# A change to a kernel

A Trainium2 kernel in raw Bass. Each change is traced through the code before it is run; then its result is given, and at the end why.

## The inputs

From the reference program:

~~~python
D_MODEL = 1024
BATCH = 1
SEQ = 2048
DEPTH = 2
EPS = 1e-6
GLA_HEADS = 4
GLA_DK = 64
GLA_DV = 128
GLA_GATE_RANK = 16
GLA_TAU = 16.0
GLA_CHUNK = 64
GLA_WIDTH = GLA_HEADS * GLA_DV
MLA_HEADS = 4
MLA_Q_RANK = 256
MLA_KV_RANK = 128
MLA_NOPE = 128
MLA_ROPE = 64
MLA_V = 128
MLA_QBLOCK = 128
MLA_WIDTH = MLA_HEADS * MLA_V
ROPE_THETA = 10000.0
SG_GROUPS = 8
SG_WIDTH = 2 * D_MODEL
SG_CHUNK = 128
N_EVEN = (DEPTH + 1) // 2
N_ODD = DEPTH // 2
EVEN_SPLITS = (GLA_HEADS * GLA_DK, GLA_HEADS * GLA_DK, GLA_WIDTH, GLA_GATE_RANK, GLA_GATE_RANK, GLA_WIDTH,
               MLA_Q_RANK, MLA_KV_RANK, MLA_ROPE, MLA_WIDTH)
EVEN_IN = sum(EVEN_SPLITS)
ODD_IN = 3 * SG_WIDTH
kernel_name = "hybrid_gla_mla_gmlp_encoder"
_drawn_inputs = setup_inputs
def setup_inputs(seed: int = 0) -> dict:
    key = jax.random.key(seed)
    ks = jax.random.split(key, 32)
    nrm = lambda k, shape, s: jax.random.normal(k, shape, jnp.float32) * s
    gain = lambda k, shape: 1.0 + nrm(k, shape, 0.02)
    D = D_MODEL
    x = nrm(ks[0], (BATCH, SEQ, D), 1.0)
    c = nrm(ks[1], (BATCH, D), 1.0)
    positions = jnp.arange(SEQ, dtype=jnp.int32)[None, :] + jax.random.randint(ks[2], (BATCH, 1), 0, 1024, jnp.int32)
    return {
        "x": x,
        "c": c,
        "positions": positions,
        "w_mod": nrm(ks[3], (DEPTH, D, 3 * D), 0.5 * D ** -0.5),
        "b_mod": nrm(ks[4], (DEPTH, 3 * D), 0.1),
        "g_pre": gain(ks[5], (DEPTH, D)),
        "g_post": gain(ks[6], (DEPTH, D)),
        "w_in_e": nrm(ks[7], (N_EVEN, D, EVEN_IN), D ** -0.5),
        "gla_w_gate_f": nrm(ks[8], (N_EVEN, GLA_GATE_RANK, GLA_HEADS * GLA_DK), GLA_GATE_RANK ** -0.5),
        "gla_b_gate_f": nrm(ks[9], (N_EVEN, GLA_HEADS * GLA_DK), 0.5),
        "gla_w_gate_b": nrm(ks[10], (N_EVEN, GLA_GATE_RANK, GLA_HEADS * GLA_DK), GLA_GATE_RANK ** -0.5),
        "gla_b_gate_b": nrm(ks[11], (N_EVEN, GLA_HEADS * GLA_DK), 0.5),
        "gla_g_norm": gain(ks[12], (N_EVEN, GLA_DV)),
        "mla_g_q": gain(ks[13], (N_EVEN, MLA_Q_RANK)),
        "mla_w_uq": nrm(ks[14], (N_EVEN, MLA_Q_RANK, MLA_HEADS * (MLA_NOPE + MLA_ROPE)), MLA_Q_RANK ** -0.5),
        "mla_g_kv": gain(ks[15], (N_EVEN, MLA_KV_RANK)),
        "mla_w_ukv": nrm(ks[16], (N_EVEN, MLA_KV_RANK, MLA_HEADS * (MLA_NOPE + MLA_V)), MLA_KV_RANK ** -0.5),
        "w_out_e": nrm(ks[17], (N_EVEN, GLA_WIDTH + MLA_WIDTH, D), (GLA_WIDTH + MLA_WIDTH) ** -0.5),
        "w_in_o": nrm(ks[18], (N_ODD, D, ODD_IN), D ** -0.5),
        "sg_g_norm": gain(ks[19], (N_ODD, SG_WIDTH)),
        "sg_b_norm": nrm(ks[20], (N_ODD, SG_WIDTH), 0.02),
        "sg_w_s": nrm(ks[21], (N_ODD, SG_GROUPS, SG_CHUNK, SG_CHUNK), SG_CHUNK ** -0.5),
        "sg_b_s": 1.0 + nrm(ks[22], (N_ODD, SG_GROUPS, SG_CHUNK), 0.1),
        "w_out_o": nrm(ks[23], (N_ODD, SG_WIDTH, D), SG_WIDTH ** -0.5),
    }
def setup_inputs(seed=0):
    import zlib
    import numpy as np
    out = dict(_drawn_inputs(seed))
    spreads = {}
    factors = {'g_pre': 3.381,
     'g_post': 6.079,
     'gla_g_norm': 8.0,
     'mla_g_q': 8.0,
     'mla_g_kv': 8.0,
     'sg_g_norm': 8.0,
     'sg_b_norm': 8.0,
     'sg_b_s': 2.708}
    for name, (base, spread) in spreads.items():
        noise = np.random.default_rng([zlib.crc32(name.encode()), seed]).standard_normal(out[name].shape)
        drawn = base * np.exp(spread * noise) if base else spread * noise
        out[name] = __import__('jax').numpy.asarray(drawn.astype(out[name].dtype))
    for name, factor in factors.items():
        out[name] = (out[name] * factor).astype(out[name].dtype)
    return out
~~~

## The kernel

This version passes the check below. Parts that the changes do not touch are left out, as marked.

~~~python
from contextlib import ExitStack
import numpy as np
import concourse.bass as bass
from concourse import mybir
F32 = mybir.dt.float32
F32R = mybir.dt.float32r
I32 = mybir.dt.int32
ALU = mybir.AluOpType
ACT = mybir.ActivationFunctionType
AX = mybir.AxisListType.X
ds = bass.ds
P = 128
D = 1024
S = 2048
KD = D // P
NT = S // P
NB = S // 512
EPS = 1e-6
TAU = 16.0
# ... lines 20 to 35 left out
C_SLOT = {**{T_GK + n: C_KQ + n for n in range(4)}, **{T_GV + n: C_V + n for n in range(4)},
# ... lines 37 to 42 left out
def emit(nc, a, out):
# ... lines 44 to 56 left out
    with ExitStack() as ctx:
        def sem(name):
            return ctx.enter_context(nc.semaphore(name))
        def at(name, off, shape, dt=F32):
            return nc.alloc_sbuf_tensor_at(name, shape, dt, offset=off)
        K = 1024
# ... lines 63 to 116 left out
        def gate_rows(sp):
            for l in range(2):
                sp.dma_start(gate[:, l, :], a["gpost"][l:l + 1, :].broadcast_to([P, D])).then_inc(s_gp, 16)
# ... lines 120 to 158 left out
        def norm_load(sp, l, groups):
            src = a["x"] if l == 0 else x1
            for g in groups:
# ... lines 162 to 169 left out
                dst = xt[:, g % 2, :, :] if l == 0 else (xt4 if g == 4 else xt5)[:, :, :]
                sp.dma_start(dst, src[q * 512:(q + 1) * 512, :].rearrange("(t p) d -> p t d", p=P)
# ... lines 172 to 184 left out
        def h_block(m):
            return (m % 8, slice((m // 8 % 4) * 512, (m // 8 % 4 + 1) * 512))
# ... lines 187 to 190 left out
        def norm_act(act, m):
# ... lines 192 to 194 left out
            if k % 2 == 0:
# ... lines 196 to 198 left out
                act.activation(nt(l)[:, m % 4, :], PS[:, h_bank(m), :], ACT.Identity, bias=mod_b[:, l, k:k + 1],
                               scale=mod_a[:, l, k:k + 1]).then_inc(s_h32[0], 1)
                act.activation(hTh[:, k, b], PS[:, h_bank(m), :], ACT.Identity, bias=mod_b[:, l, k:k + 1],
                               scale=mod_a[:, l, k:k + 1]).then_inc(s_hh, 1)
# ... lines 203 to 205 left out
        def norm_pool_front(pool, g):
            for p in range(2):
                c = slice(32 + 4 * (g % 2) + 2 * p, 34 + 4 * (g % 2) + 2 * p)
                r = slice(40 + 4 * (g % 2) + 2 * p, 42 + 4 * (g % 2) + 2 * p)
# ... lines 210 to 258 left out
        def tile_split(pool, g, h, s, w):
# ... lines 260 to 263 left out
            pool.tensor_tensor(hi, w[0][:, s, :], zero[:, 0:1].broadcast_to([P, D]), ALU.add).then_inc(s_whi, 1)
            pool.wait_ge(s_whi, g + 1)
            pool.tensor_tensor(lo, w[0][:, s, :], hi.bitcast(F32), ALU.subtract).then_inc(s_wlo, 1)
        def tile_block(pe, s, tb, bank, w, normed=None):
            b = slice(tb * 512, (tb + 1) * 512)
# ... lines 269 to 283 left out
        def proj_store(sp, j):
            g, tb = BLOCKS[j]
            sp.wait_ge(s_pev, j + 1)
            if g in C_SLOT:
                dst = chnk[4 * tb:4 * tb + 4, :, C_SLOT[g], :].rearrange("t p c -> p t c")
                sp.dma_start(dst, pev[:, j % 2, :].rearrange("p (t c) -> p t c", t=4)).then_inc(s_pst[j % 2], 16)
# ... lines 290 to 398 left out
        NG = 8
        UNITS = [(n, 2 * half + u) for n in (2, 3, 0, 1) for half in range(2) for u in range(2)]
        def gates_load(sp):
            sp.wait_ge(s_tp, 32)
            sp.wait_ge(s_hl, 32)
            for dst, src in ((gw2[:, :], a["w2"]), (gb2[:, :], a["b2"]), (ggn[:, :], a["gnorm"]),
                             (gmask[:, :], a["cst"][:, C_MASK:C_INVF])):
                sp.dma_start(dst, src).then_inc(s_gc, 16)
# ... lines 407 to 424 left out
        def gates_act(act, i):
# ... lines 426 to 428 left out
            for u in range(2):
                act.wait_ge(s_gl, 2 * i + u + 1)
                act.activation(gt1[:, u, :], PS[:, 2 + 2 * (i % 2) + u, :], ACT.Abs, bias=gb2[:, n:n + 1]).then_inc(s_ga, 1)
            act.wait_ge(s_ga, 6 * i + 2)
            act.activation(gt1[:, :, :], gt1[:, :, :], ACT.Exp, scale=-1.0).then_inc(s_ga, 2)
            act.wait_ge(s_ga, 6 * i + 4)
            act.activation(gt1[:, :, :], gt1[:, :, :], ACT.Ln, bias=1.0).then_inc(s_ga, 2)
# ... lines 436 to 494 left out
        s_las = [sem("s_las0"), sem("s_las1")]
# ... lines 496 to 513 left out
        def level_store(sp, y):
# ... lines 515 to 517 left out
            sp.dma_start(gla_a[t, :, 2 * p:2 * p + 2, :], l_att[:, p, :, :]).then_inc(s_las[p], 16)
        def level_distances(dve, y):
# ... lines 520 to 525 left out
            for l, w in enumerate(LEVELS):
# ... lines 527 to 533 left out
                dve.tensor_tensor(x[:, :, :, 0, :], mid0.unsqueeze(3).broadcast_to([P, 2, n, w]), fe[:, :, :, 0, :], ALU.subtract
                                  ).then_inc(s_mf, 1)
                dve.tensor_tensor(x[:, :, :, 1, :], ef[:, :, :, 1, :], mid1.unsqueeze(3).broadcast_to([P, 2, n, w]), ALU.subtract
                                  ).then_inc(s_mf, 1)
        def level_exp(act, y):
            act.wait_ge(s_mf, 2 * NLV * (y + 1))
            x = xa[:, y % 2].rearrange("p d l c -> p (d l c)")
            act.activation(x, x, ACT.Exp, scale=1.0 / TAU).then_inc(s_mx, 1)
        def level_products(dve, y):
# ... lines 543 to 545 left out
            dve.tensor_tensor(xa[:, p], xa[:, p], l_kq[:, t % 2 * 2 + p].unsqueeze(2).broadcast_to([P, 2, NLV, P]), ALU.mult
                              ).then_inc(s_mq, 1)
        def level_pe(pe, y):
# ... lines 549 to 554 left out
            for l in range(NLV + 1):
                o = (l - 1) % (NLV + 1) * HB
                for b in range(2):
                    mine = slice(HB * b, HB * b + HB)
                    its = slice(HB * (1 - b), HB * (2 - b)) if l == 0 else mine
                    for h in range(2):
                        r = slice(DK * h, DK * h + DK)
# ... lines 562 to 565 left out
        def level_sums(dve, y):
# ... lines 567 to 571 left out
            dve.tensor_tensor(x, PS[:, 2 + 2 * p:4 + 2 * p, 0:NLV * HB], gmask[:, :].unsqueeze(1).broadcast_to([P, 2, NLV * HB]),
# ... lines 573 to 579 left out
            if t:
                dve.wait_ge(s_las[p], 16 * t)
            for b in range(2):
                mine = slice(HB * b, HB * b + HB)
                dve.tensor_tensor(l_att[mine, p, :, mine], x[mine, :, 0:HB], x[mine, :, 2 * HB:3 * HB], ALU.add).then_inc(s_ma, 1)
        def level_across(act, y):
            t, p = y // 2, y % 2
            act.wait_ge(s_mm, y + 1)
            if t:
                act.wait_ge(s_las[p], 16 * t)
            for b in range(2):
                mine = slice(HB * b, HB * b + HB)
# ... lines 592 to 631 left out
        def back_factors(act, n):
            act.wait_ge(s_bl[1], 16 * (n + 1))
            act.activation(et[:, :, :], et[:, :, :], ACT.Exp, scale=1.0 / TAU).then_inc(s_bx, 1)
# ... lines 635 to 672 left out
        def back_contribution(pe, n):
# ... lines 674 to 677 left out
            for h in range(GH):
                r = slice(DK * (h % 2), DK * (h % 2) + DK)
# ... lines 680 to 683 left out
        def proj_sp(sp):
# ... lines 685 to 692 left out
            proj_load(sp, 6)
            proj_store(sp, 8 + NG)
            gates_store(sp, NG - 1)
            for tp in ((0, 0), (0, 1)):
                level_fe(sp, *tp)
            level_kq(sp, 0, 0)
            level_fe(sp, 1, 0)
            for y in range(NU):
                j, n = 17 + 2 * y, y - Y_BACK
                if y and y % 2 == 0 and j // 4 + 2 < N_TILES:
                    proj_load(sp, j // 4 + 2)
                if 0 <= n < NT - 1:
                    back_store_s(sp, n)
# ... lines 706 to 712 stand in the diff
                        main_fk(sp, t)
                proj_store(sp, j)
                if y == NU - 1:
                    level_store(sp, y - 3)
                    for t in range(2):
                        main_att(sp, t)
                    main_vs(sp, 1)
                if n == -1:
                    back_load(sp, 0)
                    back_decay(sp, 0)
                if y == 0:
                    for tp in ((0, 1), (1, 0)):
                        level_kq(sp, *tp)
# ... lines 726 to 745 left out
        def proj_act(act):
# ... lines 747 to 752 left out
            for y in range(NU):
# ... lines 754 to 764 left out
                if y == NU - 1:
# ... lines 766 to 768 left out
                    main_turned(act, 0)
# ... lines 770 to 784 left out
                if y:
                    level_products(dve, y - 1)
                if n >= 0:
                    back_turned(dve, n)
                if y >= 2:
                    level_sums(dve, y - 2)
                if n == -2:
                    back_start(dve)
                if n >= -1 and n + 1 < NT:
                    back_weighted(dve, n + 1)
            level_products(dve, NU - 1)
        def proj_pool(pool):
# ... lines 797 to 803 stand in the diff
        def proj_pe(pe):
            for i in range(NG):
                proj_block(pe, 8 + i)
                if i:
                    gates_pe(pe, i - 1)
            proj_block(pe, 8 + NG)
            gates_pe(pe, NG - 1)
            for y in range(NU):
                j, n = 17 + 2 * y, y - Y_BACK
                proj_block(pe, j)
                if n >= 0:
                    back_turn(pe, n)
# ... lines 816 to 821 left out
        M0 = H0
# ... lines 823 to 844 left out
        krl = at("krl", M0 + 103 * K, [P, S], F32R)
        kr32 = at("kr32", M0 + 103 * K, [P, S])
        wqh = at("wqh", M0 + 111 * K, [P, 2, D], F32R)
        wql = at("wql", M0 + 119 * K, [P, 2, D], F32R)
        cq32 = at("cq32", M0 + 127 * K, [P, 2, S])
        cql = at("cql", M0 + 127 * K, [P, 2, S], F32R)
        cqh = at("cqh", M0 + 143 * K, [P, 2, S], F32R)
        wq = at("wq", M0 + 79 * K, [P, 2, 512])
        wqn = at("wqn", M0 + 83 * K, [P, MH, QR])
        wkn = at("wkn", M0 + 190 * K, [P, MH, KVR])
        nst = at("nst", M0 + 159 * K, [P, 2, 512])
        rst = at("rst", M0 + 163 * K, [P, 2, 512])
# ... lines 857 to 866 stand in the diff
        mturn0 = at("mturn0", M0 + 149 * K, [P, 512])
        wv = at("wv", M0 + 188 * K, [P, MH * MV])
        wvh = at("wvh", M0 + 192 * K, [P, MH * MV], F32R)
        wvl = at("wvl", M0 + 194 * K, [P, MH * MV], F32R)
        mcol = at("mcol", X0 + 69 * K + 576, [P, 8])
# ... lines 872 to 877 stand in the diff
        s_krl, E_krl = s_gst, 32 * NG
        s_krd, E_krd = s_gcum, 4 * NG
        s_pw = sem("s_pw")
        s_pkv, E_pkv = s_gmin, 4 * NG
        s_pwh = sem("s_pwh")
        s_pwl, E_pwl = s_ga, 6 * NG
        s_psq = sem("s_psq")
        s_pss = sem("s_pss")
        s_pr = sem("s_pr")
        s_prb = sem("s_prb")
        s_pn = sem("s_pn")
        s_ph = sem("s_ph")
# ... lines 890 to 893 left out
        s_qd = sem("s_qd")
# ... lines 895 to 908 left out
        s_mrb = sem("s_mrb")
        s_mor = sem("s_mor")
        s_mgz = sem("s_mgz")
        s_mst = [sem("s_mst0"), sem("s_mst1")]
        s_mzl, E_mzl = s_ll, 16 * NT
        s_mla, E_mla = s_lk, 16 * NT // 2
        s_wqr, E_wqr = s_bl[0], 32 * NT
        s_fold, E_fold = s_bl[1], 16 * NT
        def blk(tb):
            return slice(tb * 512, (tb + 1) * 512)
        Q_COL = {1: 0, 3: 1, 4: 4, 5: 6, 6: 2, 7: 5, 8: 7, 9: 3}
        Q_ORD = {n: o for o, n in enumerate(Q_COL)}
# ... lines 921 to 927 stand in the diff
            return 3 + (10 * tb + n + 1) % 3
        def lat_read(pe, g):
            tb, n = divmod(g, 10)
            if n == 0:
                pe.wait_ge(s_pr, 2 * tb + 2)
            elif n == 2:
                pe.wait_ge(s_pn, tb + 1)
            elif n in NOPE_USE:
                pe.wait_ge(s_qa, 4 * tb + NOPE_USE.index(n) + 1)
            else:
                pe.wait_ge(s_qd, 6 * tb + {4: 1, 5: 2, 7: 4, 8: 5}[n])
        def lat_load(sp, tb):
            if tb >= 2:
# ... lines 941 to 950 stand in the diff
            sp.dma_start(mcol[:, 5:6], a["gkv"]).then_inc(s_rot, 16)
        def lat_weights(sp):
            sp.dma_start(wqn[:, :, :], a["wqn"]).then_inc(s_pw, 16)
            sp.dma_start(wkn[:, :, :], a["wkn"]).then_inc(s_pw, 16)
            sp.dma_start(wq[:, :, :], a["wq"]).then_inc(s_wqr, 16)
        def rope_keys(sp, tb):
            if tb:
                sp.wait_ge(s_krl, E_krl + 80 * tb)
            for dst, to, src, n in ((kr32, 0, 0, 64), (kr32, 64, 0, 64), (krs, 0, 32, 32), (krs, 32, 0, 64), (krs, 96, 0, 32)):
                sp.dma_start(dst[to:to + n, blk(tb)], projT[T_GA, O_RKR + src:O_RKR + src + n, blk(tb)]).then_inc(s_krl, 16)
        def nope_store(act, tb, n):
            m = 4 * tb + n
            act.wait_ge(s_qa, m + 1)
            act.dma_start(q_all[:, n * S + tb * 512:n * S + (tb + 1) * 512], nst[:, n % 2, :]).then_inc(s_qn[n % 2], 16)
        def rope_store(sp, tb, r):
            sp.wait_ge(s_qd, 6 * tb + 3 * r + 3)
            for h in range(2):
# ... lines 968 to 975 stand in the diff
                lat_load(sp, 2 + t // 4)
            for r in range(2):
                if t >= 4 + r and (t - r) % 4 == 0:
                    rope_store(sp, (t - r) // 4 - 1, r)
        def fold_pe(pe):
            pe.wait_ge(s_pw, 32)
            pe.wait_ge(s_mm, NU)
            pe.wait_ge(s_mb, NU)
            for k in range(2):
                for h in range(MH):
                    mm = pe.matmul(PS[:, 3 + 2 * k, h * KVR:(h + 1) * KVR], wqn[:, h, k * P:(k + 1) * P], wkn[:, h, :],
                                   start=True, stop=True)
                mm.then_inc(s_fold, 1)
        def lat_weights_act(act):
            act.wait_ge(s_rot, 48)
            act.wait_ge(s_wqr, E_wqr + 16)
            for k in range(2):
                act.activation(wqh[:, k, 512:], wq[:, k, :], ACT.Identity, bias=zero[:, 0:1], scale=mcol[:, 3 + k:4 + k]).then_inc(s_pwh, 1)
            main_turned(act, 1)
            for k in range(2):
                act.wait_ge(s_fold, E_fold + k + 1)
                act.activation(wqh[:, k, 0:512], PS[:, 3 + 2 * k, :], ACT.Identity, bias=zero[:, 0:1], scale=mcol[:, 3 + k:4 + k]
                               ).then_inc(s_pwh, 1)
        def lat_weights_dve(dve):
            dve.wait_ge(s_rot, 48)
            for k in range(2):
                dve.wait_ge(s_pwh, k + 1)
                dve.scalar_tensor_tensor(wql[:, k, 512:], wq[:, k, :], mcol[:, 3 + k:4 + k], wqh[:, k, 512:].bitcast(F32),
                                         ALU.mult, ALU.subtract).then_inc(s_pwl, 1)
            for k in range(2):
                dve.wait_ge(s_pwh, k + 3)
                dve.scalar_tensor_tensor(wql[:, k, 0:512], PS[:, 3 + 2 * k, :], mcol[:, 3 + k:4 + k], wqh[:, k, 0:512].bitcast(F32),
                                         ALU.mult, ALU.subtract).then_inc(s_pwl, 1)
        def lat_act(act, t):
            tb, ph = t // 4, t % 4
            if ph == 0 and 1 <= tb:
                act.wait_ge(s_krd, E_krd + 4 * (tb - 1) + 3)
                act.activation(krh[:, blk(tb - 1)], kr32[:, blk(tb - 1)], ACT.Copy).then_inc(s_ph, 1)
            if t == 0:
                lat_weights_act(act)
            if ph == 0 and tb < NB:
                act.wait_ge(s_pl[tb % 2], 32 * (tb // 2 + 1))
                if tb:
                    act.wait_ge(s_pss, tb)
# ... lines 1020 to 1035 stand in the diff
            if t == 5:
                act.wait_ge(s_pkv, E_pkv + 16)
                act.activation(wvh[:, :], wv[:, :], ACT.Copy).then_inc(s_pwh, 1)
        def lat_evict(act, t):
            if 2 <= t:
                m = t - 2
                tb, n = m // 4, NOPE_USE[m % 4]
                act.wait_ge(s_qp, 8 * tb + Q_ORD[n] + 1)
                if m >= 2:
                    act.wait_ge(s_qn[m % 2], 16 * (m // 2))
                act.activation(nst[:, m % 2, :], PS[:, l_bank(tb, n), :], ACT.Copy).then_inc(s_qa, 1)
        def lat_dve(dve, t):
            tb, ph = t // 4, t % 4
            if t == 0:
                lat_weights_dve(dve)
            if ph == 0 and 1 <= tb:
                b = blk(tb - 1)
                dve.wait_ge(s_ph, 3 * tb)
                dve.tensor_tensor(krl[:, b], kr32[:, b], krh[:, b].bitcast(F32), ALU.subtract).then_inc(s_krd, 1)
            if ph == 0 and tb < NB:
                b = blk(tb)
                dve.wait_ge(s_ph, 3 * tb + 1)
                dve.wait_ge(s_psq, 2 * tb + 2)
                dve.tensor_tensor(cql[:, :, b], cq32[:, :, b], cqh[:, :, b].bitcast(F32), ALU.subtract).then_inc(s_plo, 1)
            if ph == 1 and tb < NB:
                r = slice(4 * tb, 4 * tb + 4)
                dve.wait_ge(s_pss, tb + 1)
                dve.tensor_scalar(rq2[:, 0, r], PS[:, l_bank(tb, 0), 0:4], 1.0 / QR / SM_SCALE ** 2, EPS / SM_SCALE ** 2, ALU.mult,
                                  ALU.add).then_inc(s_pr, 1)
                dve.tensor_scalar(rq2[:, 1, r], PS[:, l_bank(tb, 0), 4:8], 1.0 / KVR, EPS, ALU.mult, ALU.add).then_inc(s_pr, 1)
            if ph == 2 and tb < NB:
                dve.wait_ge(s_prb, tb + 1)
                dve.scalar_tensor_tensor(ck32[:, blk(tb)], ck32[:, blk(tb)], mcol[:, 5:6], PS[:, l_bank(tb, 2), :], ALU.mult, ALU.mult
                                         ).then_inc(s_pn, 1)
# ... lines 1070 to 1076 stand in the diff
                dve.tensor_tensor(kr32[:, b], kr32[:, b], krs[:, b], ALU.add).then_inc(s_krd, 1)
                dve.wait_ge(s_ph, 3 * tb + 2)
                dve.tensor_tensor(ckl[:, b], ck32[:, b], ckh[:, b].bitcast(F32), ALU.subtract).then_inc(s_plo, 1)
            if t == 6:
                dve.wait_ge(s_pwh, 5)
                dve.tensor_tensor(wvl[:, :], wv[:, :], wvh[:, :].bitcast(F32), ALU.subtract).then_inc(s_pwl, 1)
            if 1 <= t <= NT:
                tb, ph = lat_phase(t)
                r = ph - 3
                if r >= 0:
                    n = SWAP_USE[r]
                    dve.wait_ge(s_qp, 8 * tb + Q_ORD[n] + 1)
                    if r:
                        dve.wait_ge(s_qd, 6 * tb + 3)
                    elif tb:
                        dve.wait_ge(s_qd, 6 * tb)
                    dve.tensor_tensor(rsw[:, r, :], PS[:, l_bank(tb, n), :], sinb[:, tb % 2, :], ALU.mult).then_inc(s_qd, 1)
                    dve.wait_ge(s_qd, 6 * tb + 3 * r + 2)
                    dve.tensor_tensor(rst[:, r, :], rst[:, r, :], rsw[:, r, :], ALU.add).then_inc(s_qd, 1)
                if 0 <= r + 1 < 2:
                    r, n = r + 1, ROT_USE[r + 1]
# ... lines 1098 to 1121 stand in the diff
            elif k == 2:
                pool.tensor_scalar(turn[:, :], ang, float(1 / (2 * np.pi)), magic, ALU.mult, ALU.add).then_inc(s_ang, 1)
            elif k == 3:
                pool.tensor_scalar(turn[:, :], turn[:, :], -magic, None, ALU.add).then_inc(s_ang, 1)
            elif k == N_ANG - 1:
                pool.tensor_scalar(ang, ang, lim, -lim, ALU.min, ALU.max).then_inc(s_ang, 1)
            elif k % 2 == 0:
                pool.tensor_scalar(mturned[:, :], turn[:, :], -(c1, c2, c3)[k // 2 - 2], None, ALU.mult).then_inc(s_ang, 1)
# ... lines 1130 to 1140 stand in the diff
                pool.wait_ge(s_pr, 2 * tb + 2)
                pool.tensor_tensor(r, r, negh[:, 0:8].rearrange("p (a b) -> p a b", a=2), ALU.pow).then_inc(s_pk, 1)
        def lat_pe(pe, t, part):
            if not 1 <= t <= NT:
                return
            tb, ph = lat_phase(t)
            for n in LAT_USES[ph][part]:
                bank = PS[:, l_bank(tb, n), :]
                if 10 * tb + n >= 3:
                    lat_read(pe, 10 * tb + n - 3)
                if n == 0:
                    pe.wait_ge(s_psq, 2 * tb + 2)
                    for u in range(4):
                        tok = slice(u * P, (u + 1) * P)
# ... lines 1155 to 1158 left out
                elif n == 2:
                    pe.wait_ge(s_pk, tb + 1)
                    for u in range(4):
                        mm = pe.matmul(bank[:, u * P:(u + 1) * P], rq2[:, 1, 4 * tb + u:4 * tb + u + 1].broadcast_to([P, P]),
                                       ident[:, :], start=True, stop=True)
                    mm.then_inc(s_prb, 1)
                else:
# ... lines 1166 to 1169 left out
                    c = slice(Q_COL[n] * P, (Q_COL[n] + 1) * P)
                    for k in range(2):
                        pe.matmul(bank, wqh[:, k, c], cqh[:, k, blk(tb)], start=(k == 0), stop=False)
                        pe.matmul(bank, wqh[:, k, c], cql[:, k, blk(tb)], start=False, stop=False)
                        mm = pe.matmul(bank, wql[:, k, c], cqh[:, k, blk(tb)], start=False, stop=(k == 1))
# ... lines 1175 to 1181 left out
        def main_att(sp, t):
            for u in range(2):
                sp.wait_ge(s_las[u], 16 * (t + 1))
# ... lines 1185 to 1189 left out
        def main_factors(act, t):
# ... lines 1191 to 1195 left out
            act.activation(m_x[p][:, 0, :, :], m_fe[s][:, 0], ACT.Exp, scale=1.0 / TAU).then_inc(s_msx, 1)
            for h in range(2):
                act.activation(m_x[p][:, 1, h, :], m_fe[s][:, 1, h, :], ACT.Exp, bias=gtots[:, 2 + h, t:t + 1],
                               scale=-1.0 / TAU).then_inc(s_msx, 1)
                act.activation(m_x[p][:, 2, h, :], m_fe[s][:, 0, h, :], ACT.Exp, bias=gtots[:, h, t:t + 1],
                               scale=-1.0 / TAU).then_inc(s_msx, 1)
        def main_sp(sp):
# ... lines 1203 to 1208 left out
                main_att(sp, t)
            def load_z(t):
                if t >= 4:
                    sp.wait_ge(s_mgz, t - 3)
                sp.dma_start(m_z[t % 4][:, :, :], chnk[t, :, C_Z:C_Z + 4, :]).then_inc(s_mzl[t % 4], 16)
            def store(t):
                sp.wait_ge(s_mgz, t + 1)
                sp.dma_start(mixT[0:GH, :, t * P:(t + 1) * P].rearrange("h p c -> p h c"), og[:, t % 2, :, :]
                             ).then_inc(s_mst[t % 2], 16)
            lat_load(sp, 0)
            level_store(sp, NU - 2)
            for j in (NBLK - 2, NBLK - 1):
                stored(sp, j)
# ... lines 1222 to 1228 stand in the diff
            load_z(2)
            load_z(3)
            lat_load(sp, 1)
            sp.dma_start(wv[:, :], a["wvl"].rearrange("p h c -> p (h c)")).then_inc(s_pkv, 16)
            for u in range(2):
                sp.wait_ge(s_las[u], 16 * NT)
            for t in range(NT + 2):
                if t + 4 < NT:
                    load(t + 4)
                if t >= 2:
                    store(t - 2)
                    if t + 2 < NT:
                        load_z(t + 2)
# ... lines 1242 to 1248 left out
        def first_queries(sp):
            sp.wait_ge(s_pss, NB)
# ... lines 1251 to 1253 left out
            for u in range(2):
                query_load(sp, u, slice(u * P, (u + 1) * P))
        def main_turned(act, t):
            act.wait_ge(s_mkt, t + 1)
            if t >= 2:
                act.wait_ge(s_mc, t - 1)
            act.activation(m_kT[t % 2][:, :], PS[:, 6, 0:2 * P], ACT.Copy).then_inc(s_mkT, 1)
        def main_act(act):
            def squares(t):
                act.wait_ge(s_mo, t + 1)
                if t:
                    act.wait_ge(s_mss, t)
                act.activation(osq[:, :], PS[:, o_bank(t), :], ACT.Square).then_inc(s_mos, 1)
            def normed(t):
                act.wait_ge(s_mrr, 2 * t + 2)
                if t:
                    act.wait_ge(s_mrb, t)
                for h in range(GH):
                    op = act.activation(onr[:, h * P:(h + 1) * P], PS[:, o_bank(t), h * P:(h + 1) * P], ACT.Identity,
# ... lines 1273 to 1280 stand in the diff
                lat_evict(act, t)
                if 1 <= t <= NT:
                    squares(t - 1)
                if t >= 2:
                    nope_store(act, (t - 2) // 4, (t - 2) % 4)
                if t and t + 1 < NT:
# ... lines 1287 to 1292 stand in the diff
            dve.memset(m_st[:, 0, :, :], 0.0).then_inc(s_gm, 1)
            dve.tensor_scalar(ggn[:, :], ggn[:, :], float(DK) ** -0.5, None, ALU.mult).then_inc(s_gm, 1)
            dve.wait_ge(s_gm, 8)
            def q_states(t):
                s = t % 4
                dve.wait_ge(s_msx, t * 5 + 5)
                if t >= 2:
                    dve.wait_ge(s_mo, t - 1)
                for e in range(2):
                    r = slice(DK * e, DK * e + DK)
                    dve.tensor_tensor(qf[t % 2][r, :, e:GH:2, :],
                                      m_kq[s][r, :, 1].unsqueeze(1).broadcast_to([DK, 2, 2, P]),
                                      m_x[t % 2][r, 0:2], ALU.mult).then_inc(s_mqf, 1)
            def state(t):
                dve.wait_ge(s_mc, t + 1)
                if t:
                    dve.wait_ge(s_mo, t)
                    dve.wait_ge(s_ms, 2 * t)
                for p in range(2):
                    dve.scalar_tensor_tensor(m_st[:, 1 - t % 2, p, :], m_st[:, t % 2, p, :], gtot[:, p, t:t + 1],
                                             PS[:, 7, p * DV:(p + 1) * DV], ALU.mult, ALU.add).then_inc(s_ms, 1)
# ... lines 1314 to 1321 left out
            def gated(t):
                dve.wait_ge(s_mrb, t + 1)
                dve.wait_ge(s_mzl[t % 4], E_mzl + 16 * (t // 4 + 1))
                if t >= 2:
                    dve.wait_ge(s_mst[t % 2], 16 * (t // 2))
                dve.scalar_tensor_tensor(og[:, t % 2, :, :].rearrange("p h c -> p (h c)"), PS[:, n_bank(t), :], ggn[:, 0:1],
                                         m_z[t % 4][:, :, :].rearrange("p h c -> p (h c)"), ALU.mult, ALU.mult).then_inc(s_mgz, 1)
            q_states(0)
            for y in range(NU - 2, NU):
                level_sums(dve, y)
            for t in range(NT + 2):
                if 1 <= t <= NT:
# ... lines 1334 to 1343 stand in the diff
                pool.wait_ge(s_msx, t * 5 + 5)
                if t >= 2:
                    pool.wait_ge(s_mkt, t - 1)
                pool.tensor_tensor(m_kf[:, t % 2, :, :], m_kq[t % 4][:, :, 0], m_x[t % 2][:, 2, :, :], ALU.mult).then_inc(s_mkf, 1)
            def rstd(t):
                pool.wait_ge(s_mrr, 2 * t + 1)
                pool.tensor_tensor(ocol[:, t % 2, :], ocol[:, t % 2, :], negh[:, 0:GH], ALU.pow).then_inc(s_mrr, 1)
            k_state(0)
            for t in range(NT + 2):
                if 1 <= t <= NT:
                    rstd(t - 1)
                if t + 1 < NT:
# ... lines 1356 to 1360 left out
        def main_pe(pe):
# ... lines 1362 to 1364 left out
            def turn(t):
# ... lines 1366 to 1371 left out
            def contribution(t):
# ... lines 1373 to 1377 left out
                for h in range(GH):
                    r = slice(DK * (h % 2), DK * (h % 2) + DK)
# ... lines 1380 to 1411 left out
            turn(0)
            level_pe(pe, NU - 1)
            for t in range(NT + 1):
# ... lines 1415 to 1419 left out
                if t == 0:
                    turn(1)
                    fold_pe(pe)
                if t + 1 < NT and t:
                    turn(t + 1)
# ... lines 1425 to 1450 left out
        def piece_pe(pe, n):
            if n >= 2:
                pe.wait_ge(s_kl, n - 1)
            bank, tok = PS[:, 6 + n % 2, :], slice(n * P, (n + 1) * P)
# ... lines 1455 to 1480 left out
        s_oa, E_oa = s_bk, NT
        s_mlg = sem("s_mlg")
        s_rb = sem("s_rb")
        s_rz = sem("s_rz")
        s_ast = sem("s_ast")
        NP_ = NT // 2
        def heads(eng, step):
            for h in range(MH):
                step(h, 0)
                with eng.Fori(1, NP_) as i:
                    step(h, i)
        def mod1_start(pool):
# ... lines 1493 to 1499 stand in the diff
            sp.wait_ge(s_mz, 3)
            sp.dma_start(macc1[0:1, :], a["bmod"][1:2, :]).then_inc(s_gp, 16)
            sp.dma_start(maccg[0:1, :], a["bmod"][0:1, 2 * D:]).then_inc(s_gp, 16)
        def mod1_load(sp, h, i, u):
            l, c = (0, 2 * D + u * 512) if h == MH - 1 else (1, (2 * h + u) * 512)
            sp.wait_ge(s_macc, i * 2 + (h * NT + u + 2 * KD - 1))
            sp.dma_start(mw1[:, u, :], a["wmod"][l:l + 1, ds(i * P, P), c:c + 512].rearrange("a p f -> (a p) f")).then_inc(s_mw[u], 16)
        def mod1_sum(dve, h, i, u):
            acc = maccg[:, u * 512:(u + 1) * 512] if h == MH - 1 else macc1[:, (2 * h + u) * 512:(2 * h + u + 1) * 512]
            dve.wait_ge(s_mw[u], i * 16 + 16 * (h * NP_ + KD // 2 + 1))
            dve.wait_ge(s_macc, i * 2 + (h * NT + u + 2 * KD - 1))
            if h == 0 and isinstance(i, int) and i == 0 and u == 0:
                dve.wait_ge(s_gp, 80)
            dve.scalar_tensor_tensor(acc, mw1[:, u, :], cvec[:, ds(i, 1)], acc, ALU.mult, ALU.add).then_inc(s_macc, 1)
        def mod1_pe(pe):
# ... lines 1515 to 1517 left out
            for bank, src in ((1, macc1[:, 2 * D:2 * D + 512]), (2, macc1[:, 2 * D + 512:]), (3, maccg[:, 0:512])):
                mm = pe.matmul(PS[:, bank, :], ones[:, :], src, start=True, stop=True)
# ... lines 1520 to 1529 left out
        def attn_pe(pe):
            def scores(h, N, u, banks):
                pe.wait_ge(s_q, N * 3 + 9)
                for b in banks:
                    pe.wait_ge(s_exp, N * 4 + b + 1)
                    o, c = PS[:, b, :], blk(b)
# ... lines 1536 to 1540 left out
            def turn(N, u, c):
# ... lines 1542 to 1554 left out
            def values(h, I, c):
# ... lines 1556 to 1560 left out
                for k in range(4 * c, 4 * c + 4):
                    tok = slice(k * P, (k + 1) * P)
# ... lines 1563 to 1565 left out
            def step(h, i):
# ... lines 1567 to 1570 left out
                for u in range(2):
                    N = i * 2 + (h * NT + u)
                    def turn_if(c):
                        if u or not opening:
                            turn(N - 1, 1 - u, c)
# ... lines 1576 to 1617 left out
            pe.wait_ge(s_qa, 4 * NB)
            pe.wait_ge(s_qd, 6 * NB)
            pe.wait_ge(s_plo, 2 * NB)
            pe.wait_ge(s_pwl, E_pwl + 5)
            pe.wait_ge(s_krd, E_krd + 4 * NB)
            heads(pe, step)
            for p in range(2):
                for c in (2 * p, 2 * p + 1):
                    turn(MH * NT - 1, 1, c)
# ... lines 1627 to 1633 left out
        def attn_act(act):
            def exps(N, i, u, b):
# ... lines 1636 to 1638 left out
                act.activation(pb_[:, u, blk(b)], PS[:, b, :], ACT.Exp, bias=nm[:, u:u + 1],
                               scale=rq2[:, 0, ds(i * 2 + u, 1)], accum_out=rs4[:, u, b:b + 1]).then_inc(s_exp, 1)
# ... lines 1641 to 1681 left out
            act.wait_ge(s_qa, 4 * NB)
            act.wait_ge(s_krd, E_krd + 4 * NB)
            act.wait_ge(s_plo, 2 * NB)
# ... lines 1685 to 1687 left out
        def attn_dve(dve):
# ... lines 1689 to 1703 left out
            def los(N, u, c):
                dve.wait_ge(s_hi, N * 4 + c + 1)
                o = slice(4 * c, 4 * c + 4), slice(u * P, (u + 1) * P)
# ... lines 1707 to 1768 left out
        def query_split(pool, N, I, u, used=True):
# ... lines 1770 to 1772 left out
            pool.tensor_tensor(qsl[:, u, 0:3:2, :], qraw[:, u, :, :],
                               zero[:, 0:1].unsqueeze(1).broadcast_to([P, 2, P]), ALU.add).then_inc(s_q, 1)
# ... lines 1775 to 1780 left out
        def attn_pool(pool):
            def split(N, I, u):
                query_split(pool, N, I, u)
            def diagonal(N, I, u):
# ... lines 1785 to 1787 left out
                pool.tensor_tensor(diag[:, u, :], ident[:, :], rinv[:, u:u + 1].broadcast_to([P, P]), ALU.mult).then_inc(s_dg, 1)
                pool.wait_ge(s_dg, N * 3 + 7)
                pool.tensor_tensor(dgh[:, u, :], diag[:, u, :], zero[:, 0:1].broadcast_to([P, P]), ALU.add).then_inc(s_dg, 1)
# ... lines 1791 to 1799 left out
        def attn_sp(sp):
            for u in range(2):
                sp.wait_ge(s_qn[u], 32 * NB)
                sp.wait_ge(s_qr[u], 32 * NB)
# ... lines 1804 to 1874 left out
        def out_sp(sp, l, out, between=None, before=None, after=None):
# ... lines 1876 to 1948 left out
        def out_act(act, l, between=None, after=None):
# ... lines 1950 to 1966 left out
            def squares(t, i, u, bank=None):
# ... lines 1968 to 1971 left out
                act.activation(o["y"][:, u, :], PS[:, b:b + 2, :].rearrange("p b f -> p (b f)"), ACT.Square,
                               scale=D ** -0.5, accum_out=ossq[:, u:u + 1]).then_inc(s_osq, 1)
# ... lines 1974 to 2045 left out
        def out_pe(pe, l):
# ... lines 2047 to 2049 left out
            for k in range(OK[l]):
# ... lines 2051 to 2053 left out
                for t in (0, 2, 3, 1) if l and k == 0 else range(O_G):
# ... lines 2055 to 2058 left out
                    tok = slice(t * P, (t + 1) * P)
                    for half in range(2):
                        o, f = PS[:, 2 * t + half, :], slice(half * 512, half * 512 + 512)
# ... lines 2062 to 2070 left out
            def tile(t, u):
# ... lines 2072 to 2077 left out
                for k in range(OK[l]):
                    for half in range(2):
                        o, c = PS[:, 4 * u + half, :], slice(half * 512, half * 512 + 512)
# ... lines 2081 to 2224 left out
        def v_pe(pe):
            def tile(n, p):
                t = v_tile(n, p)
                pe.wait_ge(s_vev, n * NT + p + 1)
                tok, o = slice(t * P, (t + 1) * P), PS[:, p % 2, :]
# ... lines 2230 to 2323 left out
        def part_sums(pool):
            pool.wait_ge(s_hl, 64)
            for half in range(2):
                for kk in range(4):
# ... lines 2328 to 2332 left out
                    def sum_(n, dst, x, y, op, after=0):
                        if after:
                            pool.wait_ge(s_tq, E_tq + first + after)
                        pool.tensor_tensor(dst, x, y, op).then_inc(s_tq, 1)
# ... lines 2337 to 2393 left out
        def w_part(k, part):
            return wc[:, k, part, :, :].rearrange("p a c -> p (a c)")
        PIECES = ((0, 0), (1, 0), (1, 1), (0, 1))
        def pair_load(sp, j, ahead, wait=True, ns=range(4)):
# ... lines 2398 to 2435 left out
        def uz_sp(sp):
# ... lines 2437 to 2489 left out
            for dst, src in ((sbs[:, :], a["sgbs"].broadcast_to([P, SG_G * P])), (sgg[:, :], a["sgg"]), (sgb[:, :], a["sgb"])):
                sp.dma_start(dst, src).then_inc(s_zc, 16)
# ... lines 2492 to 2515 left out
        def uz_act(act):
            for k in range(2, 7):
                pair_hi(act, (0, 0, 0), 0, k)
            def unit(j):
# ... lines 2520 to 2539 left out
                for t in range(NT // 2):
                    n = NT // 2 * h + t
                    act.activation(vm[:, t, :], vm[:, t, :], ACT.Identity, bias=vnm[:, n:n + 1], scale=vrs[:, n:n + 1]
# ... lines 2543 to 2573 left out
        def uz_dve(dve):
            def unit(j):
# ... lines 2576 to 2607 left out
                for b in range(2):
                    dve.wait_ge(s_zmx, E_zmx + cnt(j, 2, b + 1))
                    dve.scalar_tensor_tensor(mT[:, b, :].rearrange("p (t i) -> p t i", t=4),
                                             PS[:, b, :].rearrange("p (t i) -> p t i", t=4), sgg[:, c],
                                             sbias[:, :].unsqueeze(1).broadcast_to([P, 4, P]), ALU.mult, ALU.add
# ... lines 2613 to 2783 left out
def lay_out(x, c, positions, w_mod, b_mod, g_pre, g_post, w_in_e, gla_w_gate_f, gla_b_gate_f,
# ... lines 2785 to 2814 left out
    return {
        "x": c_(x[0]), "cvec": c_(c[0].reshape(KD, P).T), "pos": c_(positions),
# ... lines 2817 to 2840 left out
~~~

## The check

Each version is built for the chip and then run in the instruction-level simulator with its race detector on. The run must end, and the outputs must be finite and agree with the reference within bounds. A version can fail by a data race, a semaphore race, a deadlock, NaN or inf, wrong values, a read of memory that it has not written, or a refusal by the build. The simulator fills memory that was never written with NaN and refuses most reads of bytes that still belong to an earlier tile. The race detector takes semaphore waits and drains, with what follows from them, as order. Queue order serves between TensorE's matmuls and transposes, except in the row-tile case below; on another engine it does not order a compute instruction's write after an earlier compute instruction's read, whatever the distance. It also counts as data races, when nothing orders them, two engines on one PSUM bank and 32-partition quadrant, reads included; two matmuls from different row tiles of one tiling mode into one bank and quadrant; and two Pool instructions in which different Q7 cores both read or both write the same 16 partitions, the cores being counted from each operand's start partition. A wait on an engine's compute instruction covers its earlier compute instructions. Most reads of SBUF or PSUM bytes last written under another tensor's name are refused, padding included.

## Change 1, to the kernel above

~~~diff
--- before.py
+++ after.py
@@ -706,7 +706,7 @@
                 if y == NU - 3:
                     sp.wait_ge(s_wlo, N_TILES)
                     lat_consts(sp)
-                    pos_load(sp, 0)
+                    pos_load(sp)
                 if y == NU - 1:
                     sp.wait_ge(s_pb, 8 + NBLK - 2)
                     for t in range(2):
@@ -797,7 +797,7 @@
             for g in range(2, N_TILES):
                 proj_split(pool, g)
             for k in range(N_ANG):
-                lat_angle(pool, 0, k)
+                lat_angle(pool, k)
             pool.wait_ge(s_pb, 8 + NBLK - 2)
             for p in range(2):
                 pool.memset(qf[p][:, :, :, :], 0.0).then_inc(s_gm, 1)
@@ -857,10 +857,9 @@
         rsw = at("rsw", M0 + 167 * K, [P, 2, 512])
         cosb = at("cosb", M0 + 171 * K, [P, 2, 512])
         sinb = at("sinb", M0 + 175 * K, [P, 2, 512])
-        turns = at("turns", M0 + 179 * K, [P, 512])
-        mturn = at("mturn", M0 + 181 * K, [P, 512])
-        absb = at("absb", M0 + 183 * K, [P, 512])
-        posi = at("posi", M0 + 185 * K, [P, 512], I32)
+        cosq = at("cosq", M0 + 179 * K, [P, 512])
+        sinq = at("sinq", M0 + 181 * K, [P, 2, 512])
+        absq = at("absq", M0 + 185 * K, [P, 512])
         pos0 = at("pos0", M0 + 145 * K, [P, 512], I32)
         ang0 = at("ang0", M0 + 145 * K, [P, 512])
         turns0 = at("turns0", M0 + 147 * K, [P, 512])
@@ -872,6 +871,7 @@
         rq2 = at("rq2", M0 + 196 * K + 32, [P, 2, NT])
         s_rot = sem("s_rot")
         s_pos, E_pos = s_gc, 80
+        E_trn = E_pos + 16 * NB
         s_ang = sem("s_ang")
         s_sin, E_sin = s_gl, 2 * NG
         s_pl = [sem("s_pl0"), sem("s_pl1")]
@@ -921,7 +921,6 @@
         NOPE_USE, ROT_USE, SWAP_USE = (1, 3, 6, 9), (4, 7), (5, 8)
         LAT_USES = {1: ((0,), (1,)), 2: ((2, 3), (4,)), 3: ((5,), (6, 7)), 4: ((8,), (9,))}
         N_ANG = 11
-        POS_AT = {3: 2, 7: 3}
         def lat_phase(t):
             return (t - 1) // 4, (t - 1) % 4 + 1
         def l_bank(tb, n):
@@ -941,10 +940,22 @@
                 sp.wait_ge(s_pl[tb % 2], 32)
             sp.dma_start(cq32[:, :, blk(tb)], projT[T_CQ:T_CQ + 2, :, blk(tb)].rearrange("n p c -> p n c")).then_inc(s_pl[tb % 2], 16)
             sp.dma_start(ck32[:, blk(tb)], projT[T_CKV, :, blk(tb)]).then_inc(s_pl[tb % 2], 16)
-        def pos_load(sp, tb):
+        def pos_load(sp):
+            for tb in range(NB):
+                sp.dma_start(pos0[32 * tb:32 * tb + 32, :], a["pos"][:, blk(tb)].broadcast_to([32, 512])).then_inc(s_pos, 16)
+        def turned_load(sp, tb):
+            src = slice(32 * tb, 32 * tb + 32)
             if tb:
-                sp.wait_ge(s_ang, N_ANG * (tb - 1) + 1)
-            sp.dma_start((posi if tb else pos0)[:, :], a["pos"][:, blk(tb)].broadcast_to([P, 512])).then_inc(s_pos, 16)
+                sp.wait_ge(s_pos, E_trn + 128 * tb)
+            else:
+                sp.wait_ge(s_sin, E_sin + 4)
+            if tb >= 2:
+                sp.wait_ge(s_qd, 6 * (tb - 1))
+                sp.wait_ge(s_krd, E_krd + 4 * (tb - 1))
+            for q in range(4):
+                dst = slice(32 * q, 32 * q + 32)
+                sp.dma_start(cosb[dst, tb % 2, :], cosq[src, :]).then_inc(s_pos, 16)
+                sp.dma_start(sinb[dst, tb % 2, :], sinq[src, q % 2, :]).then_inc(s_pos, 16)
         def lat_consts(sp):
             sp.dma_start(mcol[:, 0:3], a["cst"][:, C_INVF:C_N]).then_inc(s_rot, 16)
             sp.dma_start(mcol[:, 3:5], a["gq"]).then_inc(s_rot, 16)
@@ -968,8 +979,8 @@
                 c = (2 * r + h) * S + tb * 512
                 sp.dma_start(q_rot[:, c:c + 512], rst[h * ROPE:(h + 1) * ROPE, r, :]).then_inc(s_qr[r], 16)
         def lat_sp(sp, t):
-            if t in POS_AT:
-                pos_load(sp, POS_AT[t])
+            if t % 4 == 1 and t // 4 < NB:
+                turned_load(sp, t // 4)
             if t % 4 == 1 and 0 < t // 4 < NB:
                 rope_keys(sp, t // 4)
             if t in (2, 6):
@@ -1020,16 +1031,15 @@
                 act.activation(sqq[:, :, :], cq32[:, :, blk(tb)], ACT.Square).then_inc(s_psq, 1)
                 act.activation(sqk[:, :], ck32[:, blk(tb)], ACT.Square).then_inc(s_psq, 1)
                 act.activation(cqh[:, :, blk(tb)], cq32[:, :, blk(tb)], ACT.Copy).then_inc(s_ph, 1)
-            if tb < NB and ph == (1 if tb else 2):
-                act.wait_ge(s_ang, N_ANG * (tb + 1))
-                if tb >= 2:
-                    act.wait_ge(s_qd, 6 * (tb - 1))
-                    act.wait_ge(s_krd, E_krd + 4 * (tb - 1))
-                ang = cosb[:, tb % 2, :] if tb else ang0[:, :]
-                act.activation(sinb[:, tb % 2, :], ang, ACT.Sin, scale=mcol[:, 1:2]).then_inc(s_sin, 1)
-                act.activation(absb[:, :], ang, ACT.Abs).then_inc(s_sin, 1)
-                act.wait_ge(s_sin, E_sin + 3 * tb + 2)
-                act.activation(cosb[:, tb % 2, :], absb[:, :], ACT.Sin, bias=mcol[:, 2:3], scale=-1.0).then_inc(s_sin, 1)
+            if t == 1:
+                act.wait_ge(s_ang, N_ANG)
+                for u in range(2):
+                    act.wait_ge(s_las[u], 16 * NT)
+                act.activation(sinq[:, 0, :], ang0[:, :], ACT.Sin, scale=-1.0).then_inc(s_sin, 1)
+                act.activation(sinq[:, 1, :], ang0[:, :], ACT.Sin).then_inc(s_sin, 1)
+                act.activation(absq[:, :], ang0[:, :], ACT.Abs).then_inc(s_sin, 1)
+                act.wait_ge(s_sin, E_sin + 3)
+                act.activation(cosq[:, :], absq[:, :], ACT.Sin, bias=mcol[:, 2:3], scale=-1.0).then_inc(s_sin, 1)
             if ph == 3 and tb < NB:
                 act.wait_ge(s_pn, tb + 1)
                 act.activation(ckh[:, blk(tb)], ck32[:, blk(tb)], ACT.Copy).then_inc(s_ph, 1)
@@ -1070,7 +1080,7 @@
             if ph == 3 and tb < NB:
                 b = blk(tb)
                 dve.wait_ge(s_krl, E_krl + 80 * (tb + 1))
-                dve.wait_ge(s_sin, E_sin + 3 * tb + 3)
+                dve.wait_ge(s_pos, E_trn + 128 * (tb + 1))
                 dve.tensor_tensor(kr32[:, b], kr32[:, b], cosb[:, tb % 2, :], ALU.mult).then_inc(s_krd, 1)
                 dve.tensor_tensor(krs[:, b], krs[:, b], sinb[:, tb % 2, :], ALU.mult).then_inc(s_krd, 1)
                 dve.wait_ge(s_krd, E_krd + 4 * tb + 2)
@@ -1098,24 +1108,20 @@
                     dve.wait_ge(s_qp, 8 * tb + Q_ORD[n] + 1)
                     if tb:
                         dve.wait_ge(s_qr[r], 32 * tb)
-                    dve.wait_ge(s_sin, E_sin + 3 * tb + 3)
+                    dve.wait_ge(s_pos, E_trn + 128 * (tb + 1))
                     dve.tensor_tensor(rst[:, r, :], PS[:, l_bank(tb, n), :], cosb[:, tb % 2, :], ALU.mult).then_inc(s_qd, 1)
-        def lat_angle(pool, tb, k):
+        def lat_angle(pool, k):
             magic = float(np.float32(1.5 * 2 ** 23))
             c1 = 6.28125
             c2 = float(np.float32(np.round((2 * np.pi - c1) * 2 ** 20) / 2 ** 20))
             c3 = float(np.float32(2 * np.pi - c1 - c2))
             lim = float(np.nextafter(np.float32(np.pi), np.float32(0)))
-            ang = cosb[:, tb % 2, :] if tb else ang0[:, :]
-            turn, mturned = (turns, mturn) if tb >= 2 else (turns0, mturn0)
+            ang, turn, mturned = ang0[:, :], turns0, mturn0
             if k == 0:
-                pool.wait_ge(s_pos, E_pos + 16 * (tb + 1))
-                if tb >= 2:
-                    pool.wait_ge(s_qd, 6 * (tb - 1))
-                    pool.wait_ge(s_krd, E_krd + 4 * (tb - 2) + 2)
-                pool.tensor_copy(ang, (posi if tb else pos0)[:, :]).then_inc(s_ang, 1)
+                pool.wait_ge(s_pos, E_trn)
+                pool.tensor_copy(ang, pos0[:, :]).then_inc(s_ang, 1)
                 return
-            pool.wait_ge(s_ang, N_ANG * tb + k)
+            pool.wait_ge(s_ang, k)
             if k == 1:
                 pool.wait_ge(s_rot, 48)
                 pool.tensor_tensor(ang, ang, mcol[:, 0:1].broadcast_to([P, 512]), ALU.mult).then_inc(s_ang, 1)
@@ -1130,11 +1136,6 @@
             else:
                 pool.tensor_tensor(ang, ang, mturned[:, :], ALU.add).then_inc(s_ang, 1)
         def lat_pool(pool, t):
-            if t >= 2:
-                tb, part = (t + 2) // 4, (t + 2) % 4
-                if tb < NB and part < 3:
-                    for k in range(4 * part, min(4 * part + 4, N_ANG)):
-                        lat_angle(pool, tb, k)
             if t % 4 == 1 and t // 4 < NB:
                 tb = t // 4
                 r = rq2[:, :, 4 * tb:4 * tb + 4]
@@ -1222,7 +1223,6 @@
             load_z(0)
             load(2)
             level_store(sp, NU - 1)
-            pos_load(sp, 1)
             load_z(1)
             rope_keys(sp, 0)
             load(3)
@@ -1273,8 +1273,6 @@
                                         bias=zero[:, 0:1], scale=ocol[:, t % 2, h:h + 1])
                 op.then_inc(s_mor, 1)
             for t in range(NT + 2):
-                if 1 < t < NT:
-                    main_turned(act, t)
                 if t == 0:
                     for y in range(NU - 2, NU):
                         level_across(act, y)
@@ -1287,6 +1285,8 @@
                     main_factors(act, t + 1)
                 if 1 <= t <= NT:
                     normed(t - 1)
+                if t and t + 1 < NT:
+                    main_turned(act, t + 1)
                 lat_act(act, t)
         def main_dve(dve):
             dve.wait_ge(s_pb, 8 + NBLK)
@@ -1334,10 +1334,10 @@
                     mean(t - 1)
                 if t >= 2:
                     gated(t - 2)
+                if t < NT - 1:
+                    state(t)
                 if t + 1 < NT:
                     q_states(t + 1)
-                if t < NT - 1:
-                    state(t)
                 lat_dve(dve, t)
         def main_pool(pool):
             def k_state(t):
@@ -1493,7 +1493,7 @@
             for u in range(2):
                 pool.wait_ge(s_qn[u], 32 * NB)
                 pool.wait_ge(s_qr[u], 32 * NB)
-            pool.wait_ge(s_sin, E_sin + 3 * NB)
+            pool.wait_ge(s_pos, E_trn + 128 * NB)
             pool.memset(macc1[:, :], 0.0).then_inc(s_mz, 1)
             pool.memset(maccg[:, :], 0.0).then_inc(s_mz, 1)
         def mod1_rows(sp):
~~~

### Trace

1. The diff in order.
- proj_sp and proj_pool: one `pos_load(sp)`, one `lat_angle(pool, k)`.
- Buffers: `turns, mturn, absb, posi` go; `cosq` (179K), `sinq` (181K), `absq` (185K) arrive.
- `E_trn = E_pos + 16 * NB`; `POS_AT` goes.
- `pos_load` puts four token blocks on four groups of 32 partitions of `pos0`; new `turned_load` copies `cosq/sinq` to `cosb/sinb` on `s_pos`.
- lat_sp calls `turned_load` at t = 1, 5, 9, 13.
- lat_act: one Sin/Abs group at t = 1, `s_sin` +4 in all.
- lat_dve: two waits move from `s_sin` to `s_pos`.
- lat_angle and lat_pool: only the first angle pass remains.
- main_sp: `pos_load(sp, 1)` goes.
- main_act: `main_turned(act, t + 1)` runs in step t, after `normed(t-1)`.
- main_dve: `state(t)` before `q_states(t+1)`.
- mod1_start: waits `s_pos`.

2. Space. Every [P,512] fp32 tile takes 2 KiB. cosq is 179–181K, sinq 181–185K, absq 185–187K; sinb ends at 179K and wv starts at 188K. The old four filled the same 179–187K, so the total is unchanged.

3. Counts on s_pos. E_pos = 80; pos_load adds 4·16, so E_trn = 144, and Pool waits for 144. Each turned_load issues 4·2 DMAs, 128. Trip 0 waits `s_sin, E_sin + 4`; trip 1 waits 272, trip 2 waits 400, trip 3 waits 528; the end is 656 = E_trn + 128·4, which mod1_start awaits. Can increments of two trips mix beneath one wait? SP issues trip tb only after all the earlier trips' increments arrived, and trip 0 follows Act, which follows Pool's wait for 144. Every threshold therefore has one set of increments, as the full-16 rule of the Trainium skill's page "DMA: Bandwidth & Descriptors" demands.

4. Counts on s_sin and s_ang. E_sin = 16. The two Sins and Abs give 19; `act.wait_ge(s_sin, E_sin + 3)` covers Abs before cosq's Sin; that gives 20, SP's threshold. No printed `3 * tb` form survives. s_ang goes 1..11 with `pool.wait_ge(s_ang, k)`, and Act waits for 11.

5. Values. Partition 32·tb+f holds positions of block tb. Is the frequency column right for that? Formerly all 128 rows served two heads of 64, both halves using the same 32 frequencies, so mcol column 0 has period 32. The copy gives each of four groups the rows of src. `krs` puts source rows 32..63 at destination 0, so the first half needs −sin: q%2 = 0 takes `sinq[:, 0]`, made with scale −1; q%2 = 1 takes +sin. The second head repeats it. Cosine remains sin(bias − |ang|). The copied bytes keep the names cosq and sinq, and DVE reads cosb and sinb, written by those DMAs under those names.

6. Overwrites of cosb/sinb. Trip 2 at t = 9 reuses slot 0; readers are block 0's two krd products and the six s_qd operations. The waits are s_qd ≥ 6 and s_krd ≥ E+4: both cover them. Trip 3 waits 12 and E+8. Trips 0 and 1 touch different slots. DVE's sinb product in the swap comes after its ROT wait on the same block.

7. Old tenants of 171–187K. Formerly 179–183K were first written only with block 2, so something could still be live at t = 1. Act waits `s_las[u] ≥ 16 * NT` for both u before sinq, which covers the level stores. Before this it passed `squares(0)`, `normed(0)` and `main_turned(2)`: that implies out(0) on PE, mean(0) on DVE (after both level_sums) and turn(2). The level phase is thus closed. The cosb DMAs come behind s_sin and inherit this. The tenants' own declarations are left out.

8. ang0 and cqh. ang0 at 145K lies in cqh's k = 0, block 1 (143K + 2K), written by Act at t = 4. Act queue order would not order this write after Act's earlier reads; the wait for E_sin+3 covers Abs and both Sins. turns0 (147K) and mturn0 (149K) lie in blocks 2 and 3, and Pool is done with them by s_ang = 11.

9. main_turned earlier. Trips: t = 1 gives 2, t = 14 gives 15; the count equals the old range 2..15. Could Act now block itself? main_turned(2) waits s_mkt 3, from turn(2) in PE step 1. turn(2) needs k_state(2) in Pool step 1, after rstd(0), which needs mean(0), which follows squares(0); main_factors(2) comes earlier in Act step 1. All lie before the new place. lat_pe(t) wants lat_evict of the same step (n = 4 at t = 2 needs s_qa 1), also earlier. From lat_act it wants earlier steps' results: n = 0 at t = 5 needs psq from t = 4. `act.wait_ge(s_mc, t - 1)` still protects m_kT.

10. Bank 6. Act now reads it sooner. normed(t−1) waits s_mrr 2t, behind DVE's mean(t−1), and squares(t) comes after main_turned(t+1). Should the left-out sums share that bank, these orders keep it apart.

11. state before q_states. state(t) needs contribution(t), s_mo t, s_ms 2t; nothing printed makes contribution(t) need q_states(t+1), while out(t+1) belongs to the next PE step. At t = 0, contribution(0) uses m_kT from main_turned(0) in proj_act. m_x reuse: main_factors(t+1) overwrites the slot q_states(t−1) read, and squares(t−1) has waited s_mo t, behind it. The load waits for m_kq are left out.

12. SP blocking at t = 1. It waits for Act's step 1, which needs load(2) and load(1), issued before the loop, and the level stores, issued too. No load(6) or store is needed there. DVE's first s_pos wait is in lat_dve(2), and Act's step 1 needs DVE only through its step 1. No cycle.

13. Removed waits. Pool loses s_qd and s_krd waits, but its remaining lat work touches only rq2 under s_pr. Act loses s_qd and s_krd waits that protected cosb and sinb, which it no longer writes. At the end mod1_start waits for 656, so the DMA reads of cosq and sinq are over before the memsets; s_qn and s_qr cover the DVE reads.

14. Weighing. No printed line yields a fault. The riskiest access is Act's early write of sinq at t = 1 over level-phase bytes; `act.wait_ge(s_las[u], 16 * NT)` with the chain in step 7 closes it. What remains is a reliance on left-out loads, PE order or semaphore aliases. The forecast is a pass.

Verdict before the run: it passes the check (chance of passing: 80 in 100).

### Result

The version passed the check. It also gave the right result on a Trainium2 chip.

## Why change 1 passed

A near version deadlocked:

~~~text
DeadlockException: Deadlock detected!
simulate(): machine quiescent with 21 timeline(s) still parked — deadlock:
  The program has branches, so an instruction said to be still to come may never run.
  Core 0: PL is stuck at I-3101 (Memset, kernel.py:1497): s_gl (Sem132
~~~

From that version to this one:

~~~diff
--- before.py
+++ after.py
@@ -1494,5 +1494,5 @@
                 pool.wait_ge(s_qn[u], 32 * NB)
                 pool.wait_ge(s_qr[u], 32 * NB)
-            pool.wait_ge(s_sin, E_sin + 3 * NB)
+            pool.wait_ge(s_pos, E_trn + 128 * NB)
             pool.memset(macc1[:, :], 0.0).then_inc(s_mz, 1)
             pool.memset(maccg[:, :], 0.0).then_inc(s_mz, 1)
~~~

The change cuts the `s_sin` increments. The old kernel ran a Sin, an Abs and a Sin per block, 3 · 4 = 12 in all, reaching 16 + 12 = 28. The new group under `if t == 1:` runs once and adds 4, so `s_sin` (an alias of `s_gl` with `E_sin` = 16) stops at 20.

Every reader of the old count had to move. The one farthest from the edited code is in `mod1_start`. The near version kept `pool.wait_ge(s_sin, E_sin + 3 * NB)` there, a wait for 28 that nothing can meet. Its message names Pool stuck at the Memset I-3101 on `s_gl`, the first memset behind that wait; the printed text stops before the value, but the differing line and the counts give it.

This version waits `pool.wait_ge(s_pos, E_trn + 128 * NB)`. `E_trn` is 80 + 64 = 144. Four `turned_load` trips of eight DMAs add 4 · 8 · 16 = 512, so 656 is reached exactly. That wait also puts the reads of `cosq` and `sinq` before the memsets.

Inside the loop, SP's first trip waits for 20, and later trips wait for 272, 400 and 528, each the full sum of what was issued before. The rule is from the code: a wait must not exceed the sum of its semaphore's increments.

The trace in hindsight. The forecast was right. Steps 3, 4 and 13 decided it: `s_sin` ends at 20, `s_pos` at 656, and the last wait in `mod1_start` is met.

Step 6 is false in "the six s_qd operations" as readers of `cosb` and `sinb`. Per block four of the six read them: two products into `rst` and two into `rsw`; the two adds read neither. The wait for 6 still covers all four.

Step 7 rested on left-out declarations of the level-phase tiles, step 10 on a guess that bank 6 might be shared, and step 11 on left-out PE and load lines. Step 5 inferred the 32-row period of the frequency column. The result settles these doubts for this version: no race, no deadlock and right values in the check, and the right result on the chip.

To carry over. When a per-block group of increments becomes a single group, recompute the semaphore's final value and test every wait on it, also in later phases such as `mod1_start`; a wait moved to another semaphore must ask for a value that the semaphore reaches, and that it reaches only once the awaited increments are in.
